# A change to a kernel

A Trainium2 kernel in raw Bass. Each change is traced through the code before it is run; then its result is given, and at the end why.

## The inputs

From the reference program:

~~~python
D_MODEL = 2048
BATCH = 1
SEQ = 128
DEPTH = 1
DEC_BATCH = 1
DEC_SEQ = 512
PAST_LEN = 256
GRID_W = 64
N_HEADS = 16
Q_LORA = 512
KV_LORA = 256
D_NOPE = 128
D_ROPE = 64
D_V = 128
ROPE_FREQS = D_ROPE // 4
ROPE_BASE = 10000.0
Q_BLOCK = 128
GM_WIDTH = 2048
GM_GROUPS = 8
GM_GC = GM_WIDTH // GM_GROUPS
CHUNK = 128
N_EXPERTS = 16
D_FF_EXPERT = D_MODEL // 2
EC_FACTOR = 2
IN_SPLITS = (Q_LORA, KV_LORA, D_ROPE, GM_WIDTH, GM_WIDTH, D_MODEL, D_MODEL)
IN_WIDTH = sum(IN_SPLITS)
EPS = 1e-6
kernel_name = "hybrid_mla_gmlp_ec_diffusion_step"
_drawn_inputs = setup_inputs
def setup_inputs(seed: int = 0) -> dict:
    key = jax.random.key(seed)
    ks = jax.random.split(key, 32)
    f = jnp.float32
    nrm = lambda k, shape, s: jax.random.normal(k, shape, f) * s
    L, D, H = DEPTH, D_MODEL, N_HEADS
    return {
        'x_prompt': nrm(ks[0], (BATCH, SEQ, D), 1.0),
        'x_sample': nrm(ks[1], (DEC_BATCH, DEC_SEQ, D), 1.0),
        'c': nrm(ks[2], (DEC_BATCH, D), 1.0),
        'cache_ckv': nrm(ks[3], (DEC_BATCH, L, PAST_LEN, KV_LORA), 1.0),
        'cache_krope': nrm(ks[4], (DEC_BATCH, L, PAST_LEN, D_ROPE), 1.0),
        'c_ctx': nrm(ks[5], (D,), 1.0),
        'g_attn': 1.0 + nrm(ks[6], (L, D), 0.02),
        'g_ffn': 1.0 + nrm(ks[7], (L, D), 0.02),
        'w_ada': nrm(ks[8], (L, D, 6 * D), 0.5 * D ** -0.5),
        'b_ada': nrm(ks[9], (L, 6 * D), 0.02),
        'w_in': nrm(ks[10], (L, D, IN_WIDTH), D ** -0.5),
        'g_qa': 1.0 + nrm(ks[11], (L, Q_LORA), 0.02),
        'w_qb': nrm(ks[12], (L, Q_LORA, H * (D_NOPE + D_ROPE)), Q_LORA ** -0.5),
        'g_kv': 1.0 + nrm(ks[13], (L, KV_LORA), 0.02),
        'w_uk': nrm(ks[14], (L, KV_LORA, H, D_NOPE), KV_LORA ** -0.5),
        'w_uv': nrm(ks[15], (L, KV_LORA, H, D_V), KV_LORA ** -0.5),
        'w_o_mla': nrm(ks[16], (L, H * D_V, D), (H * D_V) ** -0.5),
        'g_sgu': 1.0 + nrm(ks[17], (L, GM_WIDTH), 0.02),
        'w_s': nrm(ks[18], (L, GM_GROUPS, CHUNK, CHUNK), CHUNK ** -0.5),
        'b_s': 1.0 + nrm(ks[19], (L, GM_GROUPS, CHUNK), 0.02),
        'w_o_gm': nrm(ks[20], (L, GM_WIDTH, D), GM_WIDTH ** -0.5),
        'w_out': nrm(ks[21], (L, D, D), D ** -0.5),
        'w_router': nrm(ks[22], (L, D, N_EXPERTS), D ** -0.5),
        'w_e1': nrm(ks[23], (L, N_EXPERTS, D, D_FF_EXPERT), D ** -0.5),
        'w_e3': nrm(ks[24], (L, N_EXPERTS, D, D_FF_EXPERT), D ** -0.5),
        'w_e2': nrm(ks[25], (L, N_EXPERTS, D_FF_EXPERT, D), D_FF_EXPERT ** -0.5),
        'g_final': 1.0 + nrm(ks[26], (D,), 0.02),
    }
def setup_inputs(seed=0):
    import zlib
    import numpy as np
    out = dict(_drawn_inputs(seed))
    spreads = {}
    factors = {'cache_ckv': 8.0,
     'cache_krope': 8.0,
     'g_attn': 2.893,
     'g_ffn': 8.0,
     'g_qa': 8.0,
     'w_qb': 2.703,
     'g_kv': 2.708,
     'w_uk': 3.105,
     'g_sgu': 8.0,
     'b_s': 8.0,
     'g_final': 2.896}
    for name, (base, spread) in spreads.items():
        noise = np.random.default_rng([zlib.crc32(name.encode()), seed]).standard_normal(out[name].shape)
        drawn = base * np.exp(spread * noise) if base else spread * noise
        out[name] = __import__('jax').numpy.asarray(drawn.astype(out[name].dtype))
    for name, factor in factors.items():
        out[name] = (out[name] * factor).astype(out[name].dtype)
    return out
~~~

## The kernel

This version passes the check below. Parts that the changes do not touch are left out, as marked.

~~~python
from contextlib import ExitStack
import numpy as np
import concourse.bass as bass
from concourse import mybir
ALU = mybir.AluOpType
ACT = mybir.ActivationFunctionType
AX = mybir.AxisListType
F32 = mybir.dt.float32
F32R = mybir.dt.float32r
U32 = mybir.dt.uint32
P = 128
D = 2048
KT = D // P
N_CTX, N_LAT = 128, 512
N_TOK = N_CTX + N_LAT
TT = N_TOK // P
N_PAST = 256
Q_LORA, KV_LORA, D_ROPE = 512, 256, 64
HEADS, D_NOPE, D_V = 16, 128, 128
D_Q = D_NOPE + D_ROPE
ROPE_FREQS = D_ROPE // 4
# ... lines 22 to 24 left out
EXPERTS, D_FF = 16, D // 2
CAP_LAT, CAP_CTX = 2 * N_LAT // EXPERTS, 2 * N_CTX // EXPERTS
SLOTS = CAP_LAT + CAP_CTX
NC = 512
KG = 4
PIECE = KG * NC
EPS = 1e-6
KEYT = (N_TOK + N_PAST) // P
N_KEY = KEYT * P
# ... lines 34 to 41 left out
        self.hi, self.split, self.used = sem(f"{name}_hi"), sem(f"{name}_split"), sem(f"{name}_used")
# ... lines 43 to 46 left out
    def new(self, name, shape, dtype):
        size = 4 * int(np.prod(shape[1:]))
        t = self.nc.alloc_sbuf_tensor_at(name, list(shape), dtype, offset=self.at)
        self.at += (size + 31) // 32 * 32
        assert self.at <= SBUF_TO, (name, self.at)
        return t
def phase_semaphores(ctx, nc, M):
    made = []
    ctx.callback(lambda: M.finished.append(made))
    def sem(name):
        made.append(nc.alloc_semaphore(name))
        return made[-1]
    return sem
def clear_finished(nc, M):
    while M.finished:
        nc.clear_and_free_semaphores(M.finished.pop())
# ... lines 63 to 72 left out
def product(pe, out, x_hi, x_lo, w_hi, w_lo, first, last):
    pe.matmul(out, x_hi, w_hi, start=first, stop=False)
    pe.matmul(out, x_hi, w_lo, start=False, stop=False)
    return pe.matmul(out, x_lo, w_hi, start=False, stop=last)
# ... lines 77 to 81 left out
def dense_piece(pe, st, n, g, wslot, W, x_hi, x_lo, acc, acc_ready, acc_free, evacuated, width=NC):
# ... lines 83 to 99 left out
def phase_front(nc, M, I, W, O):
    m = Map(nc, M.phase_at)
    hT_at = m.at
    M.hT_hi = m.new("hT_hi", [P, KT, N_TOK], F32R)
    M.hT_lo = m.new("hT_lo", [P, KT, N_TOK], F32R)
    M.hT_end = m.at
    half = 4 * (KT // 2) * N_TOK
# ... lines 107 to 115 left out
    M.qk_at = m.at
# ... lines 117 to 133 left out
    M.qaT_hi, M.qaT_lo = (m.new(f"qaT_{h}", [P, KG, N_TOK], F32R) for h in ("hi", "lo"))
    m.at = kr_at
    M.krT_hi, M.krT_lo = (m.new(f"krT_{h}", [P, N_KEY], F32R) for h in ("hi", "lo"))
# ... lines 137 to 142 left out
    M.wv_at = m.at = kr_at + 2 * 4 * N_KEY
# ... lines 144 to 159 left out
    M.hw_raw = [part.new(f"hw_raw{n}", [P, split_width(n) + (0 if n else 2 * HW_V)], F32) for n in range(2)]
    M.hw_hi, M.hw_lo = (part.new(f"hw_{h}", [P, 2, HW_K + HW_N + HW_R], F32R) for h in ("hi", "lo"))
    first = Map(nc, M.phase_at)
    M.third_v = [first.new(f"v_{h}2", [P, KEYT, D_V], F32R) for h in ("hi", "lo")]
    M.ckvT_hi, M.ckvT_lo = (first.new(f"ckvT_{h}", [P, 2, N_KEY], F32R) for h in ("hi", "lo"))
    M.rope_table = Map(nc, W.hi_at + 8 * PIECE).new("rope_cols_sb", [P, 2, N_TOK], F32)
    M.hw_in, M.kv_in, M.tab_in = [M.pool_sem("hw_in0"), M.pool_sem("hw_in1")], M.pool_sem("kv_in"), M.pool_sem("tab_in")
    N_CH = 2 + 4 * D // NC
# ... lines 168 to 171 left out
    ADA2_AT = [n for n in range(2 * KG, KG * N_CH - KG) if n not in (2 * KG + 1, 2 * KG + 3)]
    ADA2_AT = sorted(ADA2_AT + [n for n in range(10 * KG, KG * N_CH) if n % KG == 3 and n != 55][:BLOCKS * KT - len(ADA2_AT)])
    assert len(ADA2_AT) == BLOCKS * KT
    with ExitStack() as ctx:
        sem = phase_semaphores(ctx, nc, M)
        ps = [ctx.enter_context(nc.psum_tensor(f"i_ps{b}", [P, NC], F32)) for b in range(8)]
        def n_stores(c):
            return min(max(c - GV, 0), 4) + max(c - GA, 0)
        ident0, ident_ok, pack_in, c_sil, c_zero, c_ok, one0, one_ok = (
            sem(n) for n in ("ident0", "ident_ok", "pack_in", "c_sil", "c_zero", "c_ok", "one0", "one_ok"))
        x_in = [sem(f"x_in{b}") for b in range(3)]
# ... lines 183 to 188 left out
        acc_ready, acc_free = sem("in_acc_ready"), sem("in_acc_free")
        b_landed, b_acc, b_sum, b_row = [sem("ada2_in0"), sem("ada2_in1")], sem("ada2_acc"), sem("ada2_sum"), sem("ada2_row")
        st_sem = [M.pool_sem(f"in_store{t}") for t in range(TT)]
        b_in, mod_out = M.pool_sem("i_b_in"), M.pool_sem("i_mod_out")
        consts, consts2, past_in = M.pool_sem("qk_consts"), M.pool_sem("gm_consts"), M.pool_sem("past_in")
        ctx_out, gv_in, back_in = M.pool_sem("ctx_out"), M.pool_sem("gv_in"), M.pool_sem("qk_back_in")
        q_out, kv_out = [M.pool_sem(f"q_out{b}") for b in range(3)], [M.pool_sem(f"kv_out{b}") for b in range(2)]
        g_out = [M.pool_sem(f"gm_out{t}") for t in range(TT)]
        M.front_stored = [(st_sem[t], 16 * n_stores(N_CH)) for t in range(TT)] + [(mod_out, 64 * BLOCKS)]
        q_sq, q_var, q_std, q_inv, q_hat, q_tr, q_hi, q_lo = (sem(f"q_{n}") for n in ("sq", "var", "std", "inv", "hat", "tr", "hi", "lo"))
        k_sq, k_var, k_std, k_inv, k_hat, k_tr, k_hi, k_lo = (sem(f"k_{n}") for n in ("sq", "var", "std", "inv", "hat", "tr", "hi", "lo"))
# ... lines 200 to 206 stand in the diff
            return t[:, n % 2, 0:KG * WIDTH[n // KG]]
        def wait_chunk(engine, c, t):
# ... lines 209 to 212 left out
        @block.sync
        def _(sp):
            def load_x(t):
                if t >= 3:
                    sp.wait_ge(x_tr, 4 * (t - 2))
                sp.dma_start(x_row[t % 3][:], x_tile(I, t)).then_inc(x_in[t % 3], 16)
            def load_ada(n):
                if n >= 4:
                    sp.wait_ge(a_used, n - 3)
                sp.dma_start(W.stage[:, n % 4, :], I["w_ada1"][n // A1, n % A1]).then_inc(a_in[n % 4], 16)
# ... lines 223 to 471 left out
        def _(dve):
            def scaled(t):
# ... lines 474 to 642 left out
                if GU <= c < GA and g == 2:
                    gv_norm(c - GU)
# ... lines 645 to 651 stand in the diff
                pe.wait_ge(x_hat, t + 1)
                for q in range(4):
# ... lines 654 to 769 left out
            for c in range(1, N_CH):
                for g in range(KG):
# ... lines 772 to 782 left out
                            gm_turn(c - GU - 1, t)
# ... lines 784 to 789 stand in the diff
    return HW_K + HW_N + (0 if n % 2 else HW_R)
def load_head(sp, M, I, n):
    sp.dma_start(M.hw_raw[n % 2][:], I["w_heads_b" if n % 2 else "w_heads_a"][n // 2]).then_inc(M.hw_in[n % 2], 16)
def phase_heads(nc, M, I, W):
    raw, part_hi, part_lo = M.hw_raw, M.hw_hi, M.hw_lo
# ... lines 795 to 806 left out
    M.x_raw_at = M.phase_at + 4 * (2 * KT + KG) * N_TOK
    M.x_raw = Map(nc, M.x_raw_at).new("xT_raw", [P, 2, KG, N_TOK], F32)
    M.proj_w_in, M.proj_x_in = [M.pool_sem(f"proj_w_in{b}") for b in range(4)], [M.pool_sem(f"proj_x_in{b}") for b in range(2)]
    M.x_hi, M.x_lo = (Map(nc, M.phase_at + 4 * h * KT * N_TOK).new(f"xT_{name}", [P, KT, N_TOK], F32R) for h, name in enumerate(("hi", "lo")))
    M.first_w_lo = Map(nc, M.phase_at + 4 * 2 * KT * N_TOK).new("w_first_lo", [P, PIECE], F32R)
    m = Map(nc, M.phase_at)
    ckvT_hi, ckvT_lo = M.ckvT_hi, M.ckvT_lo
    m.at += 3 * 4 * 2 * N_KEY
    two = lambda name, shape: [[m.new(f"{name}_{h}{b}", shape, F32R) for h in ("hi", "lo")] for b in range(2)]
    qn, kn, v = two("qn", [P, N_TOK]), two("kn", [P, N_KEY]), two("v", [P, KEYT, D_V])
# ... lines 817 to 823 left out
    wv = [own_map.new(f"w_v_{h}", [P, 2, 2 * D_V], F32R) for h in ("hi", "lo")]
# ... lines 825 to 832 stand in the diff
        rot_part, rot_sum, e_hi, e_lo = sem("rot_part"), sem("rot_sum"), sem("part_hi"), sem("part_lo")
# ... lines 834 to 844 stand in the diff
            return t[:, b, 0:HW_K]
# ... lines 846 to 860 left out
        def own(n):
            return slice(D_ROPE * (n % 2), D_ROPE * (n % 2) + D_ROPE)
        def lat_scores(a, u):
            return pair[(0, 2, 3, 0)[u] if a == HEADS - 1 else 2 + u % 2][:, :, 0:HALF]
        def ctx_scores(a):
            return pair[0 if a == HEADS - 1 else 2][:, 0, HALF:HALF + P]
        def cols(u):
            return slice(2 * (u % 2), 2 * (u % 2) + 1)
        @block.sync
        def _(sp):
            def next_head(n):
                sp.wait_ge(w_lo, n - 1)
                if n % 2 == 0:
                    sp.wait_ge(wv_lo, n // 2)
                load_head(sp, M, I, n)
            next_head(2)
            for a in range(HEADS):
                if a + 3 < HEADS:
                    next_head(a + 3)
# ... lines 880 to 886 stand in the diff
                    for n in range(1, KG):
                        sp.dma_start(W.stage[:, n, :], I["w_o_gm"][0, n]).then_inc(M.proj_w_in[n], 16)
                sp.wait_ge(o_ev, a + 1)
                sp.dma_start(M.oaT[bass.ts(a, D_V), :], o_sb[a % 2][:]).then_inc(o_out[a % 2], 16)
        @block.gpsimd
        def _(pool):
            for stored, n in M.front_stored:
                pool.wait_ge(stored, n)
        @block.scalar
        def _(act):
            def weights(n):
# ... lines 898 to 904 stand in the diff
                act.wait_ge(raw_in[0], 16 * (j + 1))
                if j:
                    act.wait_ge(pv, 2 * j)
                act.activation(wv[0][:], v_raw(), ACT.Copy).then_inc(wv_hi, 1)
            def evac_qn(n):
                act.wait_ge(pq, n + 1)
                act.activation(qn[n % 2][0][:].rearrange("p (c n) -> p c n", c=2), pair[0][:, :, 0:N_TOK // 2], ACT.Copy).then_inc(e_hi, 1)
            def evac_qr(n):
# ... lines 913 to 919 stand in the diff
                for h in range(2):
                    dst, src = v_halves(n, h)
                    ins = act.activation(dst[0], src, ACT.Copy)
                ins.then_inc(e_hi, 1)
            def exp(a, u):
# ... lines 925 to 927 left out
                act.activation(prob[u % 2][:].rearrange("p (c n) -> p c n", c=2), lat_scores(a, u), ACT.Exp, bias=red[:, 1, cols(u)],
                               scale=SM_SCALE, accum_out=red[:, 2, cols(u)]).then_inc(exp_ok, 1)
            def turn_hi(a, u):
# ... lines 931 to 934 left out
                if u == 0:
                    if a >= 2:
                        act.wait_ge(o_done, a - 1)
# ... lines 938 to 950 left out
            def x_hi(k):
# ... lines 952 to 959 left out
            for a in range(LAST):
# ... lines 961 to 976 left out
                turn_hi(a, 2)
                exp(a, 3)
                if a + 2 < HEADS:
                    evac_v(a + 1)
            turn_hi(LAST - 1, 3)
            exp(LAST, 0)
            exp(LAST, 1)
            evac_v(LAST)
            turn_hi(LAST, 0)
            act.wait_ge(M.proj_x_in[0], 16)
            x_hi(0)
            x_hi(1)
            exp(LAST, 2)
            turn_hi(LAST, 1)
            x_hi(2)
            x_hi(3)
            exp(LAST, 3)
            evac_o(LAST - 1)
# ... lines 995 to 1001 stand in the diff
            lo = lambda out, src, hi: dve.tensor_tensor(out, src, hi.bitcast(F32), ALU.subtract)
            def weights(n):
                b = n % 2
                dve.wait_ge(w_hi, n + 1)
                w = slice(0, split_width(n))
                lo(part_lo[:, b, w], raw[b][:, w], part_hi[:, b, w]).then_inc(w_lo, 1)
            def weights_v(j):
                dve.wait_ge(wv_hi, j + 1)
                lo(wv[1][:], v_raw(), wv[0][:]).then_inc(wv_lo, 1)
            def evac_qn(n):
                dve.wait_ge(e_hi, 4 * n + 1 if n else 2)
                lo(qn[n % 2][1][:].rearrange("p (c n) -> p c n", c=2), pair[0][:, :, 0:N_TOK // 2],
                   qn[n % 2][0][:].rearrange("p (c n) -> p c n", c=2)).then_inc(e_lo, 1)
# ... lines 1015 to 1040 left out
            def top(a, u):
# ... lines 1042 to 1073 left out
            for a in range(LAST):
# ... lines 1075 to 1083 left out
                top(a, 1)
                turn_lo(a, 0)
                divide(a, 1)
                if a + 2 < HEADS:
                    rotate(a + 2)
                top(a, 2)
# ... lines 1090 to 1093 left out
                top(a, 3)
                turn_lo(a, 2)
                divide(a, 3)
                if a + 2 < HEADS:
                    evac_v(a + 1)
            top(LAST, 0)
            turn_lo(LAST - 1, 3)
            top(LAST, 1)
            divide(LAST, 0)
            divide(LAST, 1)
            evac_v(LAST)
            turn_lo(LAST, 0)
            top(LAST, 2)
            turn_lo(LAST, 1)
            divide(LAST, 2)
            top(LAST, 3)
# ... lines 1110 to 1123 stand in the diff
        def _(pe):
            def proj_q(n):
                b = n % 2
                pe.wait_ge(w_lo, n + 1)
                pe.wait_ge(e_lo, 4 * n - 1 if n else 1)
                for half in range(2):
                    ins = q_half(pair[0], half, q_part(part_hi, b), q_part(part_lo, b))
                ins.then_inc(pq, 1)
            def proj_rope(j):
                if j >= 2:
                    pe.wait_ge(w_lo, 2 * (j // 2) + 1)
                    pe.wait_ge(e_lo, 4 * (j - 1))
                q_half(pair[1], j % 2, rope_part(part_hi), rope_part(part_lo)).then_inc(pr, 1)
            def q_half(out, half, hi, lo):
                c = bass.ts(half, N_TOK // 2)
                for k in range(KG):
                    ins = product(pe, out[:, half, 0:N_TOK // 2], hi[:, k, :], lo[:, k, :], M.qaT_hi[:, k, c], M.qaT_lo[:, k, c],
                                  k == 0, k == KG - 1)
# ... lines 1142 to 1152 stand in the diff
                        ins = product(pe, pair[0][:, half, 0:N_KEY // 2], k_part(part_hi, b)[:, bass.ts(k, P)],
                                      k_part(part_lo, b)[:, bass.ts(k, P)], ckvT_hi[:, k, c], ckvT_lo[:, k, c],
                                      k == 0, k == 1)
                ins.then_inc(pk, 1)
            def proj_v(n):
                if n:
                    pe.wait_ge(rot_sum, min(n + 2, HEADS))
                if n >= 2:
                    pe.wait_ge(o_ev, n - 1)
                pe.wait_ge(wv_lo, n // 2 + 1)
                for i, t in enumerate(v_tiles(n)):
                    for k in range(2):
                        ins = product(pe, v_bank(n)[:, i // 2, bass.ts(i % 2, 2 * D_V)], ckvT_hi[:, k, bass.ts(t, P)], ckvT_lo[:, k, bass.ts(t, P)],
                                      wv[0][:, k, :], wv[1][:, k, :], k == 0, k == 1)
                ins.then_inc(pv, 1)
            def scores(a, u):
                b = a % 2
                if u == 0:
                    pe.wait_ge(e_lo, 4 * a + 3)
# ... lines 1172 to 1200 left out
            def mix(a):
# ... lines 1202 to 1204 left out
                pe.wait_ge(rot_sum, min(a + 4, HEADS))
# ... lines 1206 to 1209 left out
                ins.then_inc(o_done, 1)
            def mix_last():
                a, b = HEADS - 1, (HEADS - 1) % 2
                v_hi, v_lo = v[(a + 1) % 3]
                pe.wait_ge(e_lo, 4 * a + 4)
                pe.wait_ge(pt_lo, tile(a, 2))
                pe.wait_ge(o_ev, a)
                product(pe, pair[1][:, 1, 0:N_CTX], v_hi[:, 0, :], v_lo[:, 0, :], pTc[b][0][:], pTc[b][1][:], True, True)
                for q in (slice(0, N_LAT - P), slice(N_LAT - P, N_LAT)):
                    if q.start:
                        pe.wait_ge(pt_lo, tile(a, 3))
                    out = pair[1][:, 1, N_CTX:N_CTX + P] if q.start else pair[1][:, 0, q]
                    for k in range(LAT_KEYS // P):
# ... lines 1223 to 1229 stand in the diff
            proj_v(0)
            LAST = HEADS - 1
            for a in range(LAST):
# ... lines 1233 to 1238 left out
                if a + 2 < HEADS:
                    proj_rope(a + 2)
                proj_k(a + 1)
# ... lines 1242 to 1244 left out
                    mix(a - 1)
                scores(a, 3)
                turn(a, 2)
                if a + 2 < HEADS:
                    proj_v(a + 1)
            scores(LAST, 0)
            turn(LAST - 1, 3)
            scores(LAST, 1)
            proj_v(LAST)
# ... lines 1254 to 1261 left out
def phase_projects(nc, M, I, W):
    m = Map(nc, M.phase_at)
    x_hi, x_lo = M.x_hi, M.x_lo
# ... lines 1265 to 1267 left out
    x_raw = M.x_raw
# ... lines 1269 to 1279 left out
    M.logitT = m.new("logitT", [P, N_TOK], F32)
    M.stats = m.new("r_stats", [P, 4, TT], F32)
    M.softmax = m.new("r_softmax", [P, 4, TT], F32)
    M.logits = m.new("logits", [P, TT, EXPERTS], F32)
    M.part_sum = m.new("part_sum", [P, EXPERTS], F32)
# ... lines 1285 to 1292 left out
    M.xg = [[wide(first_xg[:, i, t, :]) for t in range(TT)] for i in range(2)]
    M.xg.append([wide(third_xg[:, t, :] if t < 4 else more[:, t, :]) for t in range(TT)])
    M.xg.append([wide(last_xg[:, t, :]) for t in range(TT)])
    N_CH = D // NC
    GM, MLA, OUT = range(3)
    XT = {GM: M.obT, MLA: M.oaT, OUT: M.mT}
    WT = {GM: I["w_o_gm"], MLA: I["w_o_mla"], OUT: I["w_out"]}
    PER = KG * N_CH
# ... lines 1301 to 1311 stand in the diff
        turn_out = [M.pool_sem(f"proj_turn_out{b}") for b in range(2)]
        res, tr, tr_ev = sem("res"), sem("tr"), sem("tr_ev")
        w_r_in, shift_in, ones_ok = sem("w_router_in"), sem("shift2_in"), sem("ones_ok")
        gain_in, gain_ok, xg_ok, sq_ok = M.pool_sem("proj_gain_in"), sem("gain2_ok"), sem("xg_ok"), sem("sq_ok")
# ... lines 1316 to 1325 stand in the diff
            return N_CH * s + i
        def wait_acc(engine, s, i, t):
            if t < TT - 1:
                engine.wait_ge(acc_ready, (TT - 1) * chunk(s, i) + t + 1)
            else:
                engine.wait_ge(w_used, KG * (chunk(s, i) + 1))
        def wait_free_group(engine, s, g):
            if s:
                engine.wait_ge(w_used, PER * s - KG + g + 1)
        def x_at(s, g):
            return KG * s + g
        @block.sync
        def _(sp):
            def load_w(n):
                sp.wait_ge(w_split, n - 3)
                sp.dma_start(stage(n), WT[n // PER][(n % PER) // KG, n % KG]).then_inc(w_in[n % 4], 16)
            def load_x(s, g):
                if x_at(s, g) >= 2:
                    sp.wait_ge(x_l, x_at(s, g) - 1)
                if s == MLA and g == 0:
                    for b in range(2):
                        sp.wait_ge(M.o_out[b], 16 * (HEADS // 2))
                if s == OUT:
                    for b in range(2):
# ... lines 1350 to 1356 stand in the diff
                s, r = n // PER, n % PER
# ... lines 1358 to 1371 left out
            for q in range(4):
                sp.wait_ge(w_split, N_PIECES - 3 + q)
                sp.dma_start(W.stage[:, q, :], I["w_e1"][0, q]).then_inc(M.ew_landed[q], 16)
        @block.gpsimd
        def _(pool):
# ... lines 1377 to 1390 left out
                pool.dma_start(g_row, I["g_ffn"][:, bass.ts(i, NC)].to_broadcast((P, NC))).then_inc(gain_in, 16)
# ... lines 1392 to 1397 stand in the diff
            for t in range(TT - 1):
# ... lines 1399 to 1401 left out
            for j in range(4):
# ... lines 1403 to 1408 stand in the diff
                        n = TT * i + t
# ... lines 1410 to 1438 left out
        def _(act):
# ... lines 1440 to 1458 left out
            def last_hi():
                wait_free_group(act, OUT, KG - 1)
                for t in range(TT):
                    n = TT * (N_CH - 1) + t
                    act.wait_ge(tr, n + 1)
                    act.activation(x_hi[:, KT - KG:KT, bass.ts(t, P)], ps[5 + n % 2][:].rearrange("p (j n) -> p j n", j=KG), ACT.Copy).then_inc(x_h, 1)
# ... lines 1465 to 1471 left out
            def xg_turned(i, t):
# ... lines 1473 to 1477 left out
                    dst, src = wide(xg_T), ps[5]
# ... lines 1479 to 1485 stand in the diff
            for n in range(KG, N_PIECES):
# ... lines 1487 to 1506 left out
            act.activation(ones[:, 0:1], M.ident[:, 0:1], ACT.Sqrt)
# ... lines 1508 to 1514 stand in the diff
        def _(dve):
            sub = lambda out, src, hi: dve.tensor_tensor(out, src, hi.bitcast(F32), ALU.subtract)
            def weights(n):
                dve.wait_ge(w_h, n + 1)
                sub(W.lo[:, n % 2, :], stage(n), W.hi[:, n % 2, :]).then_inc(w_split, 1)
            def x_part(s, g):
                dve.wait_ge(x_h, x_at(s, g))
                sub(x_lo[:, KG * g:KG * g + KG, :], x_raw[:, g % 2], x_hi[:, KG * g:KG * g + KG, :]).then_inc(x_l, 1)
            def last_lo():
                for t in range(TT):
                    dve.wait_ge(x_h, 3 * KG - 2 + t + 1)
                    sub(x_lo[:, KT - KG:KT, bass.ts(t, P)], ps[5 + (TT * (N_CH - 1) + t) % 2][:].rearrange("p (j n) -> p j n", j=KG),
                        x_hi[:, KT - KG:KT, bass.ts(t, P)]).then_inc(x_l, 1)
            def gains(i):
                dve.wait_ge(gain_in, 48 * (i + 1))
                for r in range(2):
                    dve.scalar_tensor_tensor(gain[:, r, :], gain[:, r, :], 1.0, g_row, ALU.add, ALU.mult).then_inc(gain_ok, 1)
# ... lines 1532 to 1540 left out
            def shift_products():
# ... lines 1542 to 1544 left out
                for r in range(2):
                    dve.tensor_tensor(shift_w[:, :, r, :], w_rp[:], shift_c[:, r, :].rearrange("p (k e) -> p k e", e=1).to_broadcast((P, KT, EXPERTS)),
                                      ALU.mult).then_inc(shift_mul, 1)
            def last_added(t):
# ... lines 1549 to 1551 left out
                dve.tensor_tensor(M.logitT[:, bass.ts(t, P)], M.logitT[:, bass.ts(t, P)], ps[L_BANK[t]][:, 0:P], ALU.add).then_inc(logit_sum, 1)
            def logit_added(i):
# ... lines 1554 to 1556 left out
                for a, b, src in ((0, P, ps[6][:, 0:P]), (P, N_TOK, ps[7][:])):
                    if i:
                        ins = dve.tensor_tensor(M.logitT[:, a:b], M.logitT[:, a:b], src, ALU.add)
# ... lines 1560 to 1562 left out
            def row_stats():
                dve.wait_ge(sq_ok, TT * N_CH)
                dve.tensor_tensor(squares[:, 0:2, :], squares[:, 0:2, :], squares[:, 2:4, :], ALU.add).then_inc(sum2, 1)
# ... lines 1566 to 1572 stand in the diff
                dve.reciprocal(M.stats[:, 3, :], M.stats[:, 2, :]).then_inc(inv, 1)
                dve.wait_ge(inv, 1)
                dve.wait_ge(logit, TT * N_CH + 1)
                dve.tensor_tensor(M.logits[:], ps[0][:, 0:TT * EXPERTS].rearrange("p (t e) -> p t e", e=EXPERTS), by_tile(M.stats[:, 3, :]), ALU.mult).then_inc(scaled, 1)
# ... lines 1577 to 1584 stand in the diff
                if s == OUT:
                    dve.wait_ge(gate_in, 32 * (i + 1))
                for t in range(TT):
                    wait_acc(dve, s, i, t)
                    dve.wait_ge(side_in[t], 16 * (c + 1 if s == GM else 2 * c + 2 - N_CH if s == MLA else c + 1 + N_CH))
                    if s == OUT:
                        if i + t:
                            dve.wait_ge(res, TT * c + t)
                        dve.tensor_tensor(res_tmp, ps[t][:], gate[:, min(t, 1), :], ALU.mult).then_inc(acc_free, 1)
                        dve.wait_ge(acc_free, TT * c + t + 1)
                        dve.tensor_tensor(side[:, t, :], side[:, t, :], res_tmp, ALU.add).then_inc(res, 1)
# ... lines 1596 to 1599 left out
                    elif s == MLA:
                        dve.tensor_tensor(side[:, t, :], ps[t][:], side[:, t, :], ALU.mult).then_inc(acc_free, 1)
                        dve.wait_ge(acc_free, TT * c + t + 1)
                        dve.tensor_tensor(more[:, t, :], side[:, t, :], more[:, t, :], ALU.add).then_inc(res, 1)
                    else:
# ... lines 1605 to 1612 stand in the diff
            for n in range(KG, N_PIECES):
                weights(n)
# ... lines 1615 to 1647 left out
        @block.tensor
        def _(pe):
            def dense(n, t):
                s, i, g = n // PER, (n % PER) // KG, n % KG
                c = chunk(s, i)
                if t == 0:
                    pe.wait_ge(w_split, n + 1)
                    if i == 0 and n:
# ... lines 1656 to 1663 stand in the diff
                if t == TT - 1:
                    ins.then_inc(w_used, 1)
                elif g == KG - 1:
                    ins.then_inc(acc_ready, 1)
            def turn(i, t):
                n = TT * i + t
                pe.wait_ge(res, TT * chunk(MLA, i) + t + 1)
                if i == N_CH - 1:
                    if t >= 2:
                        pe.wait_ge(x_l, 3 * KG - 1 + t - 1)
# ... lines 1674 to 1750 left out
def phase_experts(nc, M, I, W, O):
    PB, NP = 8, 24
    N0 = 2 * PB
    SEL = 3 * EXPERTS
# ... lines 1755 to 1780 left out
    st, sm, logits = M.stats, M.softmax, M.logits
# ... lines 1782 to 1805 left out
    stage = lambda slot: W.stage[:, slot, :] if slot < 4 else more_stage[slot - 4][:]
# ... lines 1807 to 1809 left out
    with ExitStack() as ctx:
        sem = phase_semaphores(ctx, nc, M)
        pair = [ctx.enter_context(nc.psum_tensor(f"e_ps{b}", [P, 2, NC], F32)) for b in range(4)]
# ... lines 1813 to 1815 left out
        x_tr, x_hi, x_lo, sil_ok, hid_ok, h_tr, h_hi, h_lo, y_ev = (
            sem(f"e_{n}") for n in ("x_tr", "x_hi", "x_lo", "sil_ok", "hid_ok", "h_tr", "h_hi", "h_lo", "y_ev"))
        inv, ex, ex_inv, aff_ok, aff_tr, backs, picked, picks, pick_tr, pick_ok = (
# ... lines 1819 to 1825 left out
        block = ctx.enter_context(nc.Block(no_gpsimd_drain=True))
# ... lines 1827 to 2049 left out
        def _(dve):
            dve.sem_inc(s.split, NS)
            sub = lambda out, src, part: dve.tensor_tensor(out, src, part.bitcast(F32), ALU.subtract)
            def lo(n, j, i):
                slot = j % NS
                w = j % NW if i is None else (N0 + j) % NW
                piece_lo(dve, s, n, W.lo[:, w, :], stage(slot), W.hi[:, w, :])
# ... lines 2057 to 2075 left out
            def out(e, c, n_end):
# ... lines 2077 to 2080 left out
                half = lambda t: t[:, bass.ts(c, D // 2)].rearrange("p (c n) -> p c n", c=2)
# ... lines 2082 to 2133 left out
            lat, ctx, back = slice(0, EXPERTS), slice(EXPERTS, 2 * EXPERTS), slice(2 * EXPERTS, SEL)
# ... lines 2135 to 2238 left out
        def _(pe):
# ... lines 2240 to 2252 left out
            def up(n, q, w, out, t_hi=xT_hi, t_lo=xT_lo):
                pe.wait_ge(s.split, n + 1 + NS)
                for j in range(2):
                    k = 2 * q + j
                    for c in range(2):
                        cols = slice(j * D_FF + c * NC, j * D_FF + (c + 1) * NC)
# ... lines 2259 to 2266 left out
            def last_up(n, w):
                pe.wait_ge(s.split, n + 1 + NS)
                for c in range(2):
                    for j in range(2):
                        k = KT - 2 + j
                        cols = slice(j * D_FF + c * NC, j * D_FF + (c + 1) * NC)
# ... lines 2273 to 2280 left out
            def down(e, n, c, q, w):
# ... lines 2282 to 2284 left out
                for j in range(2):
                    k = 2 * q + j
                    for cc in range(2):
                        cols = slice(j * D // 2 + cc * NC, j * D // 2 + (cc + 1) * NC)
                        ins = product(pe, pair[2 + c][0:SLOTS, cc, :], hT_hi[:, k, :], hT_lo[:, k, :], W.hi[:, w, cols], W.lo[:, w, cols], k == 0, k == HK - 1)
                ins.then_inc(s.used, 1)
            def down_plain(c, q, j):
                pe.wait_ge(s.landed[j % NS], 16 * (N0 // NS + NP // NS * (LAST - 1) + j // NS + 1))
                for jj in range(2):
                    k = 2 * q + jj
                    for cc in range(2):
                        cols = slice(jj * D // 2 + cc * NC, jj * D // 2 + (cc + 1) * NC)
# ... lines 2297 to 2371 left out
def rope_angles():
    t = np.arange(N_LAT)
    inv = 1.0 / (10000.0 ** (np.arange(ROPE_FREQS, dtype=np.float32) / ROPE_FREQS))
    inv = inv.astype(np.float32)
    return np.stack([(t // 64).astype(np.float32)[:, None] * inv, (t % 64).astype(np.float32)[:, None] * inv], 1)
def constants():
# ... lines 2378 to 2384 left out
    return {"rope_rows": np.concatenate([cos, sin], 1),
# ... lines 2386 to 2392 stand in the diff
    M.pool_sem = lambda name: outer.enter_context(nc.semaphore(name))
    keep = Map(nc, SBUF_FROM)
    M.ident = keep.new("ident", [P, P], F32)
    M.c_st = keep.new("c_st", [P, KT, 32], F32)
    W.at = keep.at
    W.stage = keep.new("w_stage", [P, 4, PIECE], F32)
    W.hi_at = keep.at
    W.hi = keep.new("w_hi", [P, 3, PIECE], F32R)
    W.lo_at = keep.at
    W.lo = keep.new("w_lo", [P, 3, PIECE], F32R)
    M.phase_at = keep.at
    dram = lambda name, shape: nc.dram_tensor(name, shape, F32, kind="Internal").ap()
    M.mod = dram("mod", [2, 6 * D])
    M.acts = dram("acts", [N_TOK, 4 * D])
    M.oaT = dram("oaT", [D, N_TOK])
    M.ma = dram("ma", [N_TOK, D])
    M.mT = dram("mT", [D, N_TOK])
    M.xn = dram("xn", [N_TOK, D])
    M.h2 = dram("h2", [N_TOK, D + 16])
    M.obT = dram("obT", [D, N_TOK])
# ... lines 2413 to 2424 stand in the diff
def pieces(w, width):
# ... lines 2426 to 2434 left out
def front_inputs(c, c_ctx, g_attn, w_ada, b_ada):
# ... lines 2436 to 2442 left out
    cols = np.concatenate([cs, by_tile(b[0:D]), by_tile(b[D:2 * D]), by_tile(g)], 1)
# ... lines 2444 to 2460 left out
def kernel(**inputs):
# ... lines 2462 to 2464 left out
    arrays, I, O = {}, {}, {}
# ... lines 2466 to 2469 left out
    w_in = np.asarray(inputs["w_in"])[0]
# ... lines 2471 to 2474 left out
    for name, a in {**rest, **constants(), **front_inputs(**front), **mix_inputs(**mix), **head_weights(**own)}.items():
        a = np.ascontiguousarray(laid_out(name, np.asarray(a)))
        arrays[f"in_{name}"] = a
        I[name] = nc.dram_tensor(f"in_{name}", a.shape, mybir.dt.from_np(a.dtype), kind="ExternalInput").ap()
    for name, shape in _OUTS.items():
        O[name] = nc.dram_tensor(f"out_{name}", shape, F32, kind="ExternalOutput").ap()
# ... lines 2481 to 2483 left out
~~~

## The check

Each version is built for the chip and then run in the instruction-level simulator with its race detector on. The run must end, and the outputs must be finite and agree with the reference within bounds. A version can fail by a data race, a semaphore race, a deadlock, NaN or inf, wrong values, a read of memory that it has not written, or a refusal by the build. The simulator fills memory that was never written with NaN and refuses most reads of bytes that still belong to an earlier tile. The race detector takes semaphore waits and drains, with what follows from them, as order. Queue order serves between TensorE's matmuls and transposes, except in the row-tile case below; on another engine it does not order a compute instruction's write after an earlier compute instruction's read, whatever the distance. It also counts as data races, when nothing orders them, two engines on one PSUM bank and 32-partition quadrant, reads included; two matmuls from different row tiles of one tiling mode into one bank and quadrant; and two Pool instructions in which different Q7 cores both read or both write the same 16 partitions, the cores being counted from each operand's start partition. A wait on an engine's compute instruction covers its earlier compute instructions. Most reads of SBUF or PSUM bytes last written under another tensor's name are refused, padding included.

## Change 1, to the kernel above

~~~diff
--- before.py
+++ after.py
@@ -200,7 +200,8 @@
         rot_part, rot = sem("k_rot_part"), sem("k_rot")
         g_sq, g_sum, g_var, g_std, g_inv, g_hat, g_mm, g_mix, g_tr, g_ev = (
             sem(f"gm_{n}") for n in ("sq", "sum", "var", "std", "inv", "hat", "mm", "mix", "tr", "ev"))
-        hw_h = sem("hw_first_hi")
+        hw_h, hw_l = sem("hw_first_hi"), sem("hw_first_lo")
+        M.first_k = M.pool_sem("proj_first_k")
         clear_finished(nc, M)
         block = ctx.enter_context(nc.Block(no_gpsimd_drain=True))
         def w_piece(t, n):
@@ -645,7 +646,7 @@
             for n in range(2):
                 w = slice(0, split_width(n))
                 dve.wait_ge(hw_h, n + 1)
-                dve.tensor_tensor(M.hw_lo[:, n, w], M.hw_raw[n][:, w], M.hw_hi[:, n, w].bitcast(F32), ALU.subtract)
+                dve.tensor_tensor(M.hw_lo[:, n, w], M.hw_raw[n][:, w], M.hw_hi[:, n, w].bitcast(F32), ALU.subtract).then_inc(hw_l, 1)
         @block.tensor
         def _(pe):
             def turn(t):
@@ -784,6 +785,15 @@
                     for b in range(BLOCKS):
                         if ADA2_AT[KT * b + KT - 1] == KG * c + g:
                             sum_rows(b)
+            pe.wait_ge(hw_l, 1)
+            pe.wait_ge(M.kv_in, 32)
+            pe.wait_ge(acc_free, TT * (N_CH - 1) + 2)
+            for half in range(2):
+                for k in range(2):
+                    cols = slice(half * N_KEY // 2, (half + 1) * N_KEY // 2)
+                    ins = product(pe, ps[half][:, 0:N_KEY // 2], M.hw_hi[:, 0, bass.ts(k, P)], M.hw_lo[:, 0, bass.ts(k, P)],
+                                  M.ckvT_hi[:, k, cols], M.ckvT_lo[:, k, cols], k == 0, k == 1)
+            ins.then_inc(M.first_k, 1)
 HW_K, HW_V = 2 * D_NOPE, 2 * D_V
 HW_N, HW_R = KG * D_NOPE, KG * 2 * D_ROPE
 def split_width(n):
@@ -825,8 +835,8 @@
     LT = N_LAT // P
     HALF = LAT_KEYS // 2
     with ExitStack() as ctx:
-        sem = phase_semaphores(ctx, nc, M)
-        pair = [ctx.enter_context(nc.psum_tensor(f"h_ps{b}", [P, 2, NC], F32)) for b in range(4)]
+        sem, proj = phase_semaphores(ctx, nc, M), M.proj_sem
+        pair = M.pair
         raw_in = M.hw_in
         w_hi, w_lo = sem("hw_hi_done"), sem("hw_lo_done")
         pq, pr, pk, pv = (sem(f"proj_{n}") for n in ("q", "rope", "k", "v"))
@@ -834,11 +844,11 @@
         s_done, mx_ok, neg_ok, exp_ok, inv_ok, p_ok, t_done, pt_hi, pt_lo, o_done, o_ev = (
             sem(n) for n in ("s_done", "mx_ok", "neg_ok", "exp_ok", "inv_ok", "p_ok", "t_done", "pt_hi", "pt_lo", "o_done", "o_ev"))
         o_out, tab_in = [M.pool_sem("o_out0"), M.pool_sem("o_out1")], M.tab_in
-        first_x_hi, first_w_hi = sem("first_x_hi"), sem("first_w_hi")
-        M.o_out = o_out
-        kv_in, wv_hi, wv_lo = M.kv_in, sem("w_v_hi_done"), sem("w_v_lo_done")
-        clear_finished(nc, M)
-        block = ctx.enter_context(nc.Block(no_gpsimd_drain=True))
+        first_x_hi, first_x_lo = sem("first_x_hi"), sem("first_x_lo")
+        M.first_x_lo, M.proj_w_hi, M.proj_w_split, M.proj_x_l = first_x_lo, proj("proj_w_hi"), proj("proj_w_split"), proj("proj_x_lo")
+        M.o_out, M.o_done, M.o_ev = o_out, o_done, o_ev
+        wv_hi, wv_lo = sem("w_v_hi_done"), sem("w_v_lo_done")
+        block = M.block
         def tile(a, u):
             return LT * a + u + 1
         def k_part(t, b):
@@ -880,7 +890,8 @@
                 if a == HEADS - 3:
                     sp.wait_ge(pq, HEADS)
                     sp.wait_ge(pr, HEADS)
-                    sp.dma_start(M.x_raw[:, 0], M.obT.rearrange("(g j p) n -> g p j n", g=KG, j=KG)[0]).then_inc(M.proj_x_in[0], 16)
+                    for g in range(2):
+                        sp.dma_start(M.x_raw[:, g], M.obT.rearrange("(g j p) n -> g p j n", g=KG, j=KG)[g]).then_inc(M.proj_x_in[g], 16)
                 if a == HEADS - 2:
                     sp.wait_ge(pv, HEADS)
                     sp.dma_start(W.stage[:, 0, :], I["w_o_gm"][0, 0]).then_inc(M.proj_w_in[0], 16)
@@ -898,7 +909,8 @@
                 b = n % 2
                 act.wait_ge(raw_in[b], 16 * (n // 2 + 1))
                 if n >= 2:
-                    act.wait_ge(pk, n - 1)
+                    if n > 2:
+                        act.wait_ge(pk, n - 2)
                     act.wait_ge(pr, n)
                 act.activation(part_hi[:, b, 0:split_width(n)], raw[b][:, 0:split_width(n)], ACT.Copy).then_inc(w_hi, 1)
             def weights_v(j):
@@ -913,7 +925,7 @@
                 act.wait_ge(rot_sum, 2 * (n // 2) + 2)
                 act.activation(qr[n % 2][own(n), :], rot[n // 2 % 2][own(n), :], ACT.Copy).then_inc(e_hi, 1)
             def evac_kn(n):
-                act.wait_ge(pk, n + 1)
+                act.wait_ge(pk if n else M.first_k, n if n else 1)
                 act.activation(kn[n % 2][0][:].rearrange("p (c n) -> p c n", c=2), pair[0][:, :, 0:N_KEY // 2], ACT.Copy).then_inc(e_hi, 1)
             def evac_v(n):
                 act.wait_ge(pv, n + 1)
@@ -995,7 +1007,7 @@
             turn_hi(LAST, 2)
             turn_hi(LAST, 3)
             act.wait_ge(M.proj_w_in[0], 16)
-            act.activation(W.hi[:, 0, :], W.stage[:, 0, :], ACT.Copy).then_inc(first_w_hi, 1)
+            act.activation(W.hi[:, 0, :], W.stage[:, 0, :], ACT.Copy).then_inc(M.proj_w_hi, 1)
             evac_o(LAST)
         @block.vector
         def _(dve):
@@ -1110,14 +1122,14 @@
             divide(LAST, 3)
             def x_lo(k):
                 dve.wait_ge(first_x_hi, k + 1)
-                lo(M.x_lo[:, k, :], M.x_raw[:, 0, k, :], M.x_hi[:, k, :])
+                lo(M.x_lo[:, k, :], M.x_raw[:, 0, k, :], M.x_hi[:, k, :]).then_inc(first_x_lo if k < KG - 1 else M.proj_x_l, 1)
             x_lo(0)
             turn_lo(LAST, 2)
             turn_lo(LAST, 3)
             x_lo(1)
             dve.wait_ge(o_done, HEADS - 1)
-            dve.wait_ge(first_w_hi, 1)
-            lo(M.first_w_lo[:], W.stage[:, 0, :], W.hi[:, 0, :])
+            dve.wait_ge(M.proj_w_hi, 1)
+            lo(M.first_w_lo[:], W.stage[:, 0, :], W.hi[:, 0, :]).then_inc(M.proj_w_split, 1)
             x_lo(2)
             x_lo(3)
         @block.tensor
@@ -1142,11 +1154,7 @@
                 return ins
             def proj_k(n):
                 b = n % 2
-                if n:
-                    pe.wait_ge(e_lo, 4 * n + 1)
-                else:
-                    pe.wait_ge(w_lo, 1)
-                    pe.wait_ge(kv_in, 32)
+                pe.wait_ge(e_lo, 4 * n + 1)
                 for half in range(2):
                     for k in range(2):
                         c = slice(half * N_KEY // 2, (half + 1) * N_KEY // 2)
@@ -1223,7 +1231,7 @@
                         ins = product(pe, out, v_hi[:, k + 1, :], v_lo[:, k + 1, :], pT[b][0][:, k, q], pT[b][1][:, k, q],
                                       k == 0, k == LAT_KEYS // P - 1)
                     ins.then_inc(o_done, 1)
-            proj_k(0)
+            pe.wait_ge(w_lo, 1)
             proj_rope(0)
             proj_rope(1)
             proj_q(0)
@@ -1301,11 +1309,10 @@
     N_PIECES = 3 * PER
     M.ew_landed = [M.pool_sem(f"ew_landed{n}") for n in range(8)]
     with ExitStack() as ctx:
-        new = phase_semaphores(ctx, nc, M)
-        sem = lambda n: new(f"proj_{n}")
-        ps = [ctx.enter_context(nc.psum_tensor(f"p_ps{b}", [P, NC], F32)) for b in range(8)]
-        w_in, w_h, w_split, w_used = M.proj_w_in, sem("w_hi"), sem("w_split"), sem("w_used")
-        x_in, x_h, x_l = M.proj_x_in, sem("x_hi"), sem("x_lo")
+        sem = lambda n: M.proj_sem(f"proj_{n}")
+        ps = [M.pair[b // 2][:, b % 2, :] for b in range(8)]
+        w_in, w_h, w_split, w_used = M.proj_w_in, M.proj_w_hi, M.proj_w_split, sem("w_used")
+        x_in, x_h, x_l = M.proj_x_in, sem("x_hi"), M.proj_x_l
         acc_ready, acc_free = sem("acc_ready"), sem("acc_free")
         side_in = [M.pool_sem(f"proj_side_in{t}") for t in range(TT)]
         gate_in, stored = M.pool_sem("proj_gate_in"), [M.pool_sem(f"proj_stored{t}") for t in range(TT)]
@@ -1316,10 +1323,9 @@
         xg_tr, xg_ev, logit, logit_sum = sem("xg_tr"), sem("xg_ev"), sem("logit"), sem("logit_sum")
         shift_mul, shift_sum, shift_ok = sem("shift_mul"), sem("shift_sum"), sem("shift_ok")
         part_zero, part_ok = sem("part_sum_zero"), sem("part_sum_ok")
-        sum2, var, std, inv, scaled, top = (sem(f"r_{n}") for n in ("sum2", "var", "std", "inv", "scaled", "top"))
+        sum2, std, inv, scaled = (sem(f"r_{n}") for n in ("sum2", "std", "inv", "scaled"))
         M.xn_stored, M.h2_stored = stored, [M.pool_sem(f"proj_h2_stored{i}") for i in range(D // NC)]
-        clear_finished(nc, M)
-        block = ctx.enter_context(nc.Block(no_gpsimd_drain=True))
+        block = M.block
         stage = lambda n: W.stage[:, n % 4, :]
         L_BANK = (6, 7, 5, 6, 7)
         def chunk(s, i):
@@ -1350,7 +1356,7 @@
                         sp.wait_ge(turn_out[b], 16 * ((TT * (g + 1) + 1 - b) // 2))
                 src = XT[s].rearrange("(g j p) n -> g p j n", g=KG, j=KG)[g]
                 sp.dma_start(x_raw[:, g % 2], src).then_inc(x_in[g % 2], 16)
-            for g in range(1, KG):
+            for g in range(2, KG):
                 load_x(GM, g)
             for n in range(KG, N_PIECES):
                 load_w(n)
@@ -1392,6 +1398,7 @@
             def store_row(i, t):
                 pool.wait_ge(xg_ok, TT * i + t + 1)
                 pool.dma_start(M.h2[bass.ts(t, P), bass.ts(i, NC)].rearrange("p (j n) -> p j n", j=KG), M.xg[i][t]).then_inc(M.h2_stored[i], 16)
+            pool.wait_ge(M.o_done, HEADS + 1)
             pool.memset(ones[:], 1.0).then_inc(ones_ok, 1)
             load(GM, 0, TT - 1)
             pool.wait_ge(w_used, 1)
@@ -1403,6 +1410,8 @@
                 pool.tensor_copy(M.part_sum[32 * j:32 * j + EXPERTS, :], M.ident[32 * j:32 * j + EXPERTS, 32 * j:32 * j + EXPERTS]).then_inc(part_ok, 1)
             for c in range(3 * N_CH):
                 s, i = c // N_CH, c % N_CH
+                if c == N_CH:
+                    clear_finished(nc, M)
                 for t in range(TT):
                     pool.wait_ge(res, TT * c + t + 1)
                     if s == MLA and i < N_CH - 1:
@@ -1479,7 +1488,6 @@
                 else:
                     dst, src = by_j(last_T, t), ps[t]
                 act.activation(dst, wide(src[:]), ACT.Copy).then_inc(xg_ev, 1)
-            act.sem_inc(w_h, 1)
             for g in range(1, KG):
                 weights(g)
                 x_part(GM, g)
@@ -1508,7 +1516,7 @@
             for t in range(TT):
                 square(N_CH - 1, t)
                 xg_turned(N_CH - 1, t)
-            act.wait_ge(var, 1)
+            act.wait_ge(sum2, 3)
             act.activation(M.stats[:, 2, :], M.stats[:, 1, :], ACT.Sqrt).then_inc(std, 1)
             act.activation(ones[:, 1:2], M.ident[:, 0:1], ACT.Exp)
         @block.vector
@@ -1566,7 +1574,7 @@
                 dve.wait_ge(sum2, 1)
                 dve.tensor_tensor(M.stats[:, 0, :], squares[:, 0, :], squares[:, 1, :], ALU.add).then_inc(sum2, 1)
                 dve.wait_ge(sum2, 2)
-                dve.tensor_scalar(M.stats[:, 1, :], M.stats[:, 0, :], 1.0 / D, EPS, ALU.mult, ALU.add).then_inc(var, 1)
+                dve.tensor_scalar(M.stats[:, 1, :], M.stats[:, 0, :], 1.0 / D, EPS, ALU.mult, ALU.add).then_inc(sum2, 1)
             def softmax_begun():
                 by_tile = lambda c: c.rearrange("p (t e) -> p t e", e=1).to_broadcast((P, TT, EXPERTS))
                 dve.wait_ge(std, 1)
@@ -1577,8 +1585,8 @@
                 dve.wait_ge(scaled, 1)
                 dve.tensor_tensor(M.logits[:], M.logits[:], shift_logit[:], ALU.add).then_inc(scaled, 1)
                 dve.wait_ge(scaled, 2)
-                dve.tensor_reduce(M.softmax[:, 0, :], M.logits[:], AX.X, ALU.max).then_inc(top, 1)
-                dve.wait_ge(top, 1)
+                dve.tensor_reduce(M.softmax[:, 0, :], M.logits[:], AX.X, ALU.max).then_inc(scaled, 1)
+                dve.wait_ge(scaled, 3)
                 dve.tensor_tensor(M.logits[:], M.logits[:], by_tile(M.softmax[:, 0, :]), ALU.subtract)
             def combine(s, i):
                 c = chunk(s, i)
@@ -1605,8 +1613,6 @@
                         dve.tensor_tensor(side[:, t, :], ps[t][:], side[:, t, :], ALU.mult).then_inc(acc_free, 1)
                         dve.wait_ge(acc_free, TT * c + t + 1)
                         dve.sem_inc(res, 1)
-            dve.sem_inc(w_split, 1)
-            dve.sem_inc(x_l, 1)
             for g in range(1, KG):
                 weights(g)
                 x_part(GM, g)
@@ -1656,8 +1662,12 @@
                         pe.wait_ge(x_l, x_at(s, g) + 1 if (s, g) != (OUT, KG - 1) else 3 * KG - 1 + TT)
                 if g == 0 and c:
                     pe.wait_ge(acc_free, TT * (c - 1) + t + 1)
+                if n == 0 and t == 2:
+                    pe.wait_ge(M.o_ev, HEADS)
                 for j in range(KG):
                     k = KG * g + j
+                    if n == 0 and t == 0:
+                        pe.wait_ge(*((M.first_x_lo, j + 1) if j < KG - 1 else (x_l, 1)))
                     w_lo = W.lo[:, n % 2, :] if n else M.first_w_lo[:]
                     ins = product(pe, ps[t][:], x_hi[:, k, bass.ts(t, P)], x_lo[:, k, bass.ts(t, P)],
                                   W.hi[:, n % 2, bass.ts(j, NC)], w_lo[:, bass.ts(j, NC)], k == 0, k == KT - 1)
@@ -2386,7 +2396,7 @@
             "rope_cols": np.concatenate([cos, cos, turned, turned], 1).reshape(N_TOK, 2, P).transpose(2, 1, 0).reshape(P, 2 * N_TOK)}
 def halves_first(a):
     return a.reshape(*a.shape[:-1], 2, 2, ROPE_FREQS).swapaxes(-2, -3).reshape(a.shape)
-def build(nc, I, O, phases=99):
+def build(nc, I, O):
     outer = ExitStack()
     M, W = Names(), Names()
     M.finished = []
@@ -2413,12 +2423,15 @@
     rounded = lambda name, shape: nc.dram_tensor(name, shape, F32R, kind="Internal").ap()
     M.qaT_hi_d, M.qaT_lo_d = (rounded(f"qaT_{h}_d", [TT, P, KG * P]) for h in ("hi", "lo"))
     M.kvT_hi_d, M.kvT_lo_d = (rounded(f"kvT_{h}_d", [P, 3, N_KEY]) for h in ("hi", "lo"))
-    todo = [lambda: phase_front(nc, M, I, W, O),
-            lambda: phase_heads(nc, M, I, W),
-            lambda: phase_projects(nc, M, I, W),
-            lambda: phase_experts(nc, M, I, W, O)]
-    for phase in todo[:phases]:
-        phase()
+    phase_front(nc, M, I, W, O)
+    with ExitStack() as ctx:
+        M.pair = [ctx.enter_context(nc.psum_tensor(f"h_ps{b}", [P, 2, NC], F32)) for b in range(4)]
+        clear_finished(nc, M)
+        M.proj_sem = phase_semaphores(ctx, nc, M)
+        M.block = ctx.enter_context(nc.Block(no_gpsimd_drain=True))
+        phase_heads(nc, M, I, W)
+        phase_projects(nc, M, I, W)
+    phase_experts(nc, M, I, W, O)
     clear_finished(nc, M)
     nc.all_engine_barrier()
     outer.close()
~~~

### Trace

1. Hunks, in order.
- Front: adds `hw_l` and pool semaphore `M.first_k`.
- Front DVE: the `M.hw_lo` subtract now increments `hw_l`.
- Front PE: twelve matmuls into `ps[0]` and `ps[1]` at the end.
- Heads: PSUM becomes `M.pair`; own block and `clear_finished` go; `first_x_lo`, `M.proj_w_hi`, `M.proj_w_split`, `M.proj_x_l`, `M.o_done`, `M.o_ev` appear.
- SP loads both groups of `x_raw`.
- ACT: `pk` waits drop by one; `evac_kn(0)` waits `M.first_k`; `first_w_hi` becomes `M.proj_w_hi`.
- DVE: `x_lo` and the first weight split gain increments.
- PE: `proj_k(0)` and its `kv_in` wait leave; its `w_lo` wait stays.
- Projects: `ps` views of `M.pair`, shared block; `load_x(GM, 1)` and three `sem_inc` calls go; `clear_finished` moves into the Pool loop; `var` and `top` fold into `sum2` and `scaled`; PE gains `M.o_ev` and `first_x_lo` waits; Pool waits `M.o_done`.
- `build`: pair, block and `proj_sem` are made around two phases.

2. Operands of the new front matmuls. `M.hw_hi[:, 0, bass.ts(k, P)]` has k = 0, 1, so columns 0 to 255 = HW_K. `hw_l >= 1` covers n = 0 of `hw_lo`, and that DVE subtract itself waited `hw_h >= 1`. `ckvT` halves are 448 columns, since N_KEY = 7·128 = 896; 448 fp32 fit one 512-column bank. `pe.wait_ge(M.kv_in, 32)` is the wait that `proj_k(0)` used to have. The issuing lines of the kv load are left out; heads' printed SP and Pool code issue none, so the loads lie in the front. The operands are legal and carry the same names as their users.

3. Banks 0 and 1 in the front: are they free? `acc_free >= TT*(N_CH-1)+2` lets tiles 0 and 1 of the last chunk be evacuated first. Whether other front work uses those two banks late rests on left-out lines. No conflict can be shown from what is printed.

4. Who reads that product, and through which tensor? Front: `ps = [... nc.psum_tensor(f"i_ps{b}", [P, NC], F32)) for b in range(8)]`, inside the front's own `with ExitStack()`. The diff does not change that line. So the new matmuls write under the names `i_ps0` and `i_ps1`, and those tensors are released when the front exits.
Then `build` allocates `M.pair` as `h_ps0`..`h_ps3`, each [P, 2, NC], 4 KiB per partition. `h_ps0` takes two banks; with the eight front banks all released it can land on banks 0 and 1, which the change relies on.

5. First trip in heads. PE begins with `pe.wait_ge(w_lo, 1)`, `proj_rope(0)`, `proj_rope(1)`, then `proj_q(0)`, which waits `e_lo >= 1`. The rope matmuls target `pair[1]`. Nothing printed writes `pair[0]` before `evac_kn(0)`: `proj_q(0)` is the first writer and its `e_lo` wait needs the k evacuation. ACT does `act.wait_ge(M.first_k, 1)` and then reads `pair[0][:, :, 0:N_KEY // 2]`, that is `h_ps0`, columns 0 to 447 of both banks.
Under the name `h_ps0` those bytes have never been written; their last writer was `i_ps0`/`i_ps1`. The check says that most reads of bytes last written under another tensor's name are refused, and nothing sets this activation's read apart. The Trainium skill's PSUM page says that data physically persists in PSUM, so a chip could give the right sums, but the check's ownership rule is stricter. Is there a line that re-establishes ownership? `M.pair` is created only after `phase_front(...)` returns, and no write or shared handle follows. The other cross-phase data (`M.ckvT_hi`, `M.hw_hi`, `M.x_raw`, `M.first_w_lo`) is passed as the same tensor object; this one is not. The read is refused on every schedule.

6. `pk` arithmetic. `proj_k` now runs for n = 1..15, so `pk` = n after head n. `weights(n)` needs `proj_k(n-2)`: n = 3 waits 1, n = 15 waits 13; n = 2 relies on the front product, ended before the block. `evac_kn(n)` waits n. Consistent.

7. Weight and x counts. `proj_w_hi` gets one from heads ACT and `proj_w_split` one from DVE, which replace the removed `sem_inc` calls. `proj_x_l` gets its 1 at k = 3, and `first_x_lo` reaches 3. PE at n = 0, t = 0 waits `first_x_lo` 1, 2, 3, then `x_l` 1. `x_in[1]` reaches 16 from the heads load, and `load_x` now starts at 2, so its count is kept.

8. The shared banks at the hand-over. `ps[2]` and `ps[3]` are `pair[1]`, where `mix_last` put its output; `o_ev >= HEADS` at t = 2 comes after ACT's `evac_o(LAST)`. `ps[0]` and `ps[1]` last held the transposed probabilities of u = 3; `mix_last` waited `pt_lo` for tile 3, after `turn_hi` and `turn_lo` had read them. Order holds there.

9. The mid-block clear. `M.finished` holds the heads semaphores when Pool reaches c = N_CH = 4. Pool has then seen `res` for chunk 3, which needs PE past its `o_ev` and `first_x_lo` waits, ACT and DVE inside projects, and SP past its heads loop because weight pieces beyond 3 were loaded. Waits on these semaphores precede the clear. Pool's own `o_done >= 17` wait matches the two increments of `mix_last`, 15 + 2.

10. `sum2` runs 1, 2, 3 with ACT waiting 3; `scaled` runs 1, 2, 3 with DVE waiting 3. Both close, unless a left-out line still names `var` or `top`, which is not visible.

11. Two residues: the second half of `x_raw` (10,240 bytes) is loaded earlier, at a = 13 after `pq` and `pr` reach 16, over bytes whose earlier tenants are partly left out; and the semaphore total cannot be formed. Both are possible faults, not shown ones.

12. Ranking. The read in `evac_kn(0)` comes early in heads, holds on every schedule, and reads `h_ps0` bytes written only as `i_ps0`/`i_ps1`. The synchronisation elsewhere traces cleanly. The forecast is a refused read of bytes that belong to an earlier tensor.

Verdict before the run: it reads memory that it has not written, or goes out of bounds (chance of passing: 24 in 100).

### Result

The version failed with a semaphore race.

~~~text
SemaphoreRace: SP (I-7611) waits for semaphore $111 hw_lo_done >= 1 but is not ordered after Pool (I-7567) (cleared it to 0), which can make it false again: on hardware the wait may pass before that, after it, or never.
~~~

## Trying a fix

The message says that SP waits on semaphore $111, `hw_lo_done`, at I-7611 without being ordered after Pool's I-7567, which cleared that number to 0. The old `phase_heads` allocated its semaphores first and called `clear_finished` afterwards, so numbers freed by the front could not return in the same phase. Change 1 puts `clear_finished(nc, M)` in `build` ahead of both phases. The freed number becomes `w_lo`, and `next_head(2)` has SP wait on it while Pool may still be clearing. Every semaphore that heads or projects allocates, `M.pool_sem` ones included, has this exposure, so a reorder in heads alone falls short. A barrier after the clear orders all engines and keeps the reuse of numbers. The patch also mends the separate name fault of step 5: the front takes its banks from `M.pair`.

~~~diff
--- before.py
+++ after.py
@@ -175,5 +175,5 @@
     with ExitStack() as ctx:
         sem = phase_semaphores(ctx, nc, M)
-        ps = [ctx.enter_context(nc.psum_tensor(f"i_ps{b}", [P, NC], F32)) for b in range(8)]
+        ps = [M.pair[b // 2][:, b % 2, :] for b in range(8)]
         def n_stores(c):
             return min(max(c - GV, 0), 4) + max(c - GA, 0)
@@ -2424,8 +2424,9 @@
     M.qaT_hi_d, M.qaT_lo_d = (rounded(f"qaT_{h}_d", [TT, P, KG * P]) for h in ("hi", "lo"))
     M.kvT_hi_d, M.kvT_lo_d = (rounded(f"kvT_{h}_d", [P, 3, N_KEY]) for h in ("hi", "lo"))
-    phase_front(nc, M, I, W, O)
     with ExitStack() as ctx:
         M.pair = [ctx.enter_context(nc.psum_tensor(f"h_ps{b}", [P, 2, NC], F32)) for b in range(4)]
+        phase_front(nc, M, I, W, O)
         clear_finished(nc, M)
+        nc.all_engine_barrier()
         M.proj_sem = phase_semaphores(ctx, nc, M)
         M.block = ctx.enter_context(nc.Block(no_gpsimd_drain=True))
~~~

The barrier stands between Pool's clear and the first use of any reused number, so SP's wait can no longer meet the clear. With one set of PSUM tensors, `evac_kn(0)` reads the name under which the front wrote. New risk: left-out front lines may use `ps` in a way that a view does not allow. The clear inside the Pool loop, or another order in the merged block, may hide a second fault. A pass is somewhat more likely than not. Chance of passing: 62 in 100.

The patched version passed the check.

The run confirms that the race is gone with both edits in (not run on a chip). The barrier cures it, at the cost of any overlap between the clear and the start of heads; allocating before the clear, with a wait for later users, is another place to mend. "Every semaphore that heads or projects allocates" is too wide: only those given a freed number are exposed. The `M.pair` edit was not tested alone, so the name fault stays unproven.

## Why change 1 failed

The message gives the rule: a wait must not be left unordered with a clear that can falsify it, and a wait that belongs to the new use of a number must come after the clear that ends the old use. Before the change, allocating ahead of `clear_finished` protected these lines.

A chip would be exposed too: engines synchronise only through semaphores, per the Trainium skill's architecture page. Stale values of `w_lo` and, if it too took a freed number, of `wv_lo` could let `load_head` overwrite `hw_raw[0]` early, or a lost increment could hang SP (both not run).

The trace in hindsight. No step visited the clear in `build`. Step 1 lists that hunk as "pair, block and `proj_sem` are made around two phases" and drops its `clear_finished(nc, M)`. Step 9 examined only the clear at `c == N_CH`, and step 12 then claimed "The synchronisation elsewhere traces cleanly", which is false. The diff shows the call removed from a place after the `sem(...)` calls in heads and added before `phase_heads`, and the printed helper name says that it also frees. Reuse of a freed number could be suspected from that.

Steps 4 and 5 named another fault: `evac_kn(0)` reads `h_ps0` after writes under `i_ps0` and `i_ps1`. The check's stated naming rule supports it, but the first run reported the semaphore race and no run showed that refusal. The patched version does not have it: `M.pair` is made before `phase_front`, whose `ps` are views of it.

To carry over. When a change moves a call that clears and frees semaphores ahead of new allocations, check whether the new semaphores can take the freed numbers, and which line orders every engine's first wait on such a semaphore, and its first increment, after the clear.
